# A change to a kernel

A Trainium2 kernel in raw Bass. Each change is traced through the code before it is run; then its result is given, and at the end why.

## The inputs

From the reference program:

~~~python
D_MODEL = 1024
BATCH = 1
SEQ = 1024
DEPTH = 1
HEAD_DIM = 64
MIX_WIDTH = D_MODEL
RWKV_WIDTH = 3 * D_MODEL // 8
LRU_WIDTH = D_MODEL // 4
SBA_WIDTH = MIX_WIDTH - RWKV_WIDTH - LRU_WIDTH
RWKV_HEADS = RWKV_WIDTH // HEAD_DIM
LRU_BLOCKS = LRU_WIDTH // HEAD_DIM
SBA_HEADS = SBA_WIDTH // HEAD_DIM
DECAY_RANK = 64
ICLR_RANK = 64
GATE_RANK = 128
RWKV_GN_EPS = 64e-5
CONV_WIDTH = 4
LRU_C = 8.0
SBA_BLOCK = 128
RWKV_COLS = 3 * RWKV_WIDTH + DECAY_RANK + ICLR_RANK + GATE_RANK
LRU_COLS = 2 * LRU_WIDTH
SBA_COLS = 3 * SBA_WIDTH
IN_COLS = RWKV_COLS + LRU_COLS + SBA_COLS
N_EXPERTS = 16
N_GROUPS = 4
EXPERTS_PER_GROUP = N_EXPERTS // N_GROUPS
TOP_K = 2
D_EXPERT = 512
MOE_BLOCK = 256
ALPHA = (2.0 * DEPTH) ** 0.25
BETA = (8.0 * DEPTH) ** -0.25
LN_EPS = 1e-5
RMS_EPS = 1e-6
kernel_name = 'hymba_rwkv7_rglru_stickbreak_grouped_moe'
~~~

The reference program's inputs, by name, type and shape:

~~~text
x: float32 [1, 1024, 1024]
w_in: float32 [1, 1024, 3072]
shift_mu: float32 [1, 1408]
rwkv_w0: float32 [1, 384]
rwkv_w_up: float32 [1, 64, 384]
rwkv_a0: float32 [1, 384]
rwkv_a_up: float32 [1, 64, 384]
rwkv_g_up: float32 [1, 128, 384]
rwkv_k_k: float32 [1, 384]
rwkv_k_a: float32 [1, 384]
rwkv_r_k: float32 [1, 384]
rwkv_ln_g: float32 [1, 384]
rwkv_ln_b: float32 [1, 384]
lru_conv_w: float32 [1, 4, 256]
lru_conv_b: float32 [1, 256]
lru_wa: float32 [1, 4, 64, 64]
lru_ba: float32 [1, 256]
lru_wx: float32 [1, 4, 64, 64]
lru_bx: float32 [1, 256]
lru_lambda: float32 [1, 256]
lru_norm_g: float32 [1, 256]
sba_norm_g: float32 [1, 384]
w_out: float32 [1, 1024, 1024]
ln1_g: float32 [1, 1024]
ln1_b: float32 [1, 1024]
ln2_g: float32 [1, 1024]
ln2_b: float32 [1, 1024]
router_w: float32 [1024, 16]
router_b: float32 [16]
exp_w_gate: float32 [1, 16, 1024, 512]
exp_w_up: float32 [1, 16, 1024, 512]
exp_w_down: float32 [1, 16, 512, 1024]
~~~

## The kernel

This version passes the check below. Parts that the changes do not touch are left out, as marked.

~~~python
import math
from contextlib import ExitStack
import concourse.bass as bass
from concourse import mybir
F32 = mybir.dt.float32
BF16 = mybir.dt.bfloat16
I32 = mybir.dt.int32
U32 = mybir.dt.uint32
U8 = mybir.dt.uint8
ALU = mybir.AluOpType
ACT = mybir.ActivationFunctionType
AX = mybir.AxisListType
D = 1024
S = 1024
P = 128
NT = S // P
KT = D // P
# ... lines 18 to 21 left out
RW_T, LRU_T, SBA_T = 11, 4, 6
RW_END = LRU_T + RW_T
CT = RW_T + LRU_T + SBA_T
V_COL = CT * P
IN_COLS = V_COL + SBA_W
HB = 512
# ... lines 28 to 33 left out
ROWS = S + P
NPE = E_N // 2
MAXR = 2 * S // C + NPE
def wait(e, sem, v):
    if v > 0:
        e.wait_ge(sem, v)
def layer_kernel(nc, t, out):
    ctx = ExitStack()
    with ctx:
# ... lines 43 to 54 left out
        restart = sb("restart", [P, S], BF16)
# ... lines 56 to 60 left out
        pc = sb("pc", [P, NPAIR, S // C])
        carry = sb("carry", [P, 2])
        RK = sb("RK", [P, RW_T + 6, S])
        RW = RK[:, 0:RW_T, :]
        KB = RK[:, RW_T:RW_T + 6, :]
        YT = sb("YT", [P, KT, S])
        SQ = sb("SQ", [P, 9, S])
        XS = sb("XS", [P, 12, S])
        TT = sb("TT", [P, 3, S])
# ... lines 70 to 77 left out
        V_CW, V_CB, V_BA, V_BX, V_LAM, V_LG = vcol(8), vcol(2), vcol(2), vcol(2), vcol(2), vcol(2)
        V_L1G, V_L1B = vcol(KT), vcol(KT)
        V_LAST = nvec[0]
        V_NMU, V_NKA = vcol(RW_T), vcol(3)
        V_C, V_NC, V_L1 = vcol(2), vcol(2), vcol(2)
        assert nvec[0] <= 96
        def v1(i):
            return vec[:, i:i + 1]
        PS = [ctx.enter_context(nc.psum_tensor(f"PS{i}", [P, 2 * HB], F32)) for i in range(4)]
        s_const = sem("consts_loaded")
        s_derived = sem("derived_consts_dve")
        s_lamc = sem("lambda_steps_act")
        s_masks = sem("masks_built_pool")
        s_masksd = sem("masks_built_dve")
        s_x = [sem(f"x_or_sums_loaded{i}") for i in range(NT)]
        s_w = [sem(f"w_in_loaded{i}") for i in range(4)]
        s_pp = sem("proj_in_psum")
        s_pa = sem("shift_kept_by_act")
        s_pd = sem("shift_done_by_dve")
        s_pe = sem("proj_copied_by_act")
        s_ts, s_ss = sem("x_sums_dve"), sem("weight_sums_pool")
        s_mp, s_me, s_md = sem("quarter_products_in_psum"), sem("quarters_copied_act"), sem("quarters_added_dve")
        s_ld, s_la, s_lp = sem("lru_dve"), sem("lru_act"), sem("lru_pe")
        s_rd, s_ra, s_rp = sem("rwkv_dve"), sem("rwkv_act"), sem("rwkv_pe")
        s_pq, s_pk, s_pz, s_pm = [sem(f"delta_{x}_in_psum") for x in ("products", "rows", "z", "level")]
        s_pt, s_pu, s_pw, s_pf = [sem(f"delta_{x}_in_psum") for x in ("inverse", "inverse_transposed", "wy", "fh")]
        s_pj, s_ps = [sem(f"delta_{x}_in_psum") for x in ("jg", "state")]
        s_px = sem("inverse_start_in_psum")
        s_ks = sem("keys_turned_pool")
        s_mk, s_tok, s_zc, s_m1 = [sem(f"delta_{x}") for x in ("products_masked", "rows_copied", "z_copied", "level_copied")]
        s_wy, s_hf, s_jg, s_st, s_so = [sem(f"delta_{x}") for x in ("wy_copied", "fh_added", "jg_copied", "state", "out")]
        s_mo, s_dec = sem("delta_rows_decayed"), sem("delta_decay_diagonals")
        s_wo, s_rc, s_op = sem("w_out_loaded"), sem("router_consts_loaded"), sem("mixed_in_psum")
        s_xr = [sem(f"x_rows_loaded{i}") for i in range(6)]
        s_n1d, s_n1a = sem("norm1_dve"), sem("norm1_act")
        s_x1p, s_x1t, s_lg = sem("residual_transposed"), sem("residualT_copied"), sem("raw_logits_in_psum")
        s_rtw, s_csp, s_csd = sem("router_weights_scaled"), sem("router_sums_in_psum"), sem("router_consts_dve")
        s_lgt, s_lgd = sem("logit_shift"), sem("logits_done")
        s_rpool, s_q, s_qd, s_qa, s_qp = [sem(f"router_{x}") for x in ("pool", "chain", "dve", "act", "pe")]
        s_tab = sem("block_table_ready")
        s_gh, s_gp, s_gates = sem("gate_one_hots"), sem("gates_in_psum"), sem("block_gates_ready")
        s_acc, s_put, s_gc = sem("sums_initialized"), sem("scatter_tokens_picked"), sem("block_gate_picked")
        s_hot, s_idp, s_idx, s_x1d = [sem(x) for x in ("dispatch_one_hots", "tokens_in_psum", "block_tokens", "x1_stored")]
        s_pick = sem("block_tokens_picked")
        s_third = [sem(f"weight_thirds_loaded{k}") for k in range(5)]
        s_xg, s_xgp, s_ta, s_td = sem("block_rows"), sem("block_transposed"), sem("xgT_act"), sem("xgT_dve")
        s_g1, s_u1, s_si, s_hd = sem("gate_in_psum"), sem("up_in_psum"), sem("silu_done"), sem("hidden_done")
        s_htp, s_htd, s_y1 = sem("hidden_transposed"), sem("hiddenT_copied"), sem("down_in_psum")
        s_hd2, s_htp2, s_hta = sem("hidden_done_2"), sem("hidden_transposed_2"), sem("hiddenT_copied_2_act")
        s_ya, s_yd, s_ys = sem("y_act"), sem("y_dve"), sem("y_stored")
        s_tick = [sem("sp_passed_wait"), sem("pool_passed_wait")]
        s_l2, s_n2a, s_out, s_scaled = sem("norm2_consts"), sem("norm2_act"), sem("out_stored"), sem("x1_scaled")
        s_f1, s_f2, s_f3, s_f4 = [sem(f"norm2_{x}") for x in ("moments_dve", "moments_act", "times_gain", "plus_bias")]
        s_init = sem("identities_set")
        s_tl, s_ul = sem("inverse_level"), sem("inverse_transposed_level")
        s_bz, s_bx, s_bv = sem("z_in_psum"), sem("attn_transposed"), sem("attn_v_in_psum")
        s_bc = sem("attn_carry_kept")
        s_bd, s_ba, s_bt, s_bo = sem("attn_dve"), sem("attn_act"), sem("attnT_copied"), sem("attn_out_copied")
        s_ns = sem("head_squares_act")
        s_na, s_np, s_nd = sem("head_norm_act"), sem("head_norm_pe"), sem("head_norm_dve")
        s_fm, s_fg, s_fq = [sem(f"rwkv_norm_{x}_in_psum") for x in ("means", "gates", "squares")]
        s_f1d, s_f2d, s_f3d, s_f4d = [sem(f"rwkv_norm_{x}") for x in ("centered", "scaled", "biased", "gated")]
        s_fa, s_fb, s_wo2 = sem("rwkv_norm_squared"), sem("rwkv_norm_root"), sem("w_out_late_loaded")
        const_loads = [(vec[:, 0:V_LAST], t["vecs"]), (w_up[:, :], t["lora_up"]), (g_up[:, :], t["g_up"]),
                       (lru_w[:, :, :, :], t["lru_w"])]
        CONSTS = 16 * len(const_loads)
        block = ctx.enter_context(nc.Block())
        def proj_sp(e):
            for ct in range(CT):
# ... lines 147 to 159 stand in the diff
        def weights_of(p):
            n = FIRST_PAIR + 2 * p
            a, b = [XS[:, 8 + (n + i) % 4, :] for i in range(2)]
            s1, s2, s4 = [WSUM[:, p % 2, i, :] for i in range(3)]
            return n, a[:, 0:HB], a[:, HB:S], b[:, 0:HB], b[:, HB:S], s1, s2, s4
        def pair_rows(p):
# ... lines 166 to 179 stand in the diff
                wait(e, s_w[(n + i) % 4], 16 * ((n + i) // 4 + 1))
            if p >= 2:
                wait(e, s_pp, n - 2)
            e.tensor_tensor(s1, b1, b2, ALU.add).then_inc(s_ss, 1)
            wait(e, s_ss, 4 * p + 1)
            e.tensor_tensor(s2, s1, a1, ALU.subtract).then_inc(s_ss, 1)
            wait(e, s_ss, 4 * p + 2)
            e.tensor_tensor(b1, a1, b1, ALU.subtract).then_inc(s_ss, 1)
            e.tensor_tensor(s4, a2, s2, ALU.subtract).then_inc(s_ss, 1)
        def quarter(p, i):
            q = 7 * p + i
            return PS[q // 2 % 2][:, q % 2 * HB:(q % 2 + 1) * HB]
        def pair_pe(e, p, after):
            n, a1, a2, b1, b2, s1, s2, s4 = weights_of(p)
            def product(i, left, right):
# ... lines 195 to 221 stand in the diff
            A, B = pair_rows(p)
            wait(e, s_mp, 5 * p + 1)
            wait(e, s_pd, r)
            e.copy(A[:, 0:HB], quarter(p, 0)).then_inc(s_me, 1)
            after(n)
            after(n + 1)
            if r >= 0:
                wait(e, s_derived, 1)
                wait(e, s_md, 7 * (p + 1))
                for i, x in enumerate((A, B)):
                    e.activation(RW[:, r + i, :], x, ACT.Identity, scale=v1(V_NMU + r + i)).then_inc(s_pa, 1)
        def pair_dve(e, p, after):
            n, r = FIRST_PAIR + 2 * p, FIRST_PAIR + 2 * p - LRU_T
            A, B = pair_rows(p)
            d0 = 7 * p
            def add(to, i, other):
# ... lines 238 to 248 stand in the diff
            wait(e, s_mp, 5 * p + 5)
            wait(e, s_md, d0 + 3)
            add(B[:, HB:S], 4, B[:, 0:HB])
            add(A[:, HB:S], 4, A[:, HB:S])
            after(n + 1)
            wait(e, s_pp, n + 1)
            wait(e, s_md, d0 + 5)
            add(B[:, 0:HB], 5, B[:, 0:HB])
            wait(e, s_pp, n + 2)
            add(A[:, HB:S], 6, A[:, HB:S])
            if r >= 0:
                for i, x in enumerate((A, B)):
                    wait(e, s_pa, r + i + 1)
                    e.scalar_tensor_tensor(RW[:, r + i, 1:S], x[:, 0:S - 1], v1(V_MU + r + i), RW[:, r + i, 1:S],
                                           ALU.mult, ALU.add).then_inc(s_pd, 1)
        def pair_at(n):
            p = (n - FIRST_PAIR) // 2
            return p if (n - FIRST_PAIR) % 2 == 0 and 0 <= p < PAIRS else None
        def paired(n):
            return FIRST_PAIR <= n < FIRST_PAIR + 2 * PAIRS
        def proj_free(e, n):
            m = n - 2
            if paired(m):
                wait(e, s_md, 7 * PAIRS - 1)
# ... lines 273 to 279 stand in the diff
            if n < CT:
                wait(e, s_w[n % 4], 16 * (n // 4 + 1))
                for half in range(2):
                    if half and paired(n - 2):
                        wait(e, s_md, 7 * PAIRS)
                    for kt in range(KT):
                        if n == 0 and half == 0:
                            wait(e, s_x[kt], 16)
                        m = e.matmul(acc[:, half * HB:(half + 1) * HB], XS[:, 8 + n % 4, kt * P:(kt + 1) * P],
                                     XS[:, kt, half * HB:(half + 1) * HB], start=kt == 0, stop=kt == KT - 1)
            else:
                i = n - CT
                if i == 0:
                    for k in range(1, 4):
                        wait(e, s_w[k], 16 * (CT // 4 + 1))
                wv = XS[:, 9:12, :].rearrange("p a b -> p (a b)").rearrange("p (k c) -> p k c", k=KT)
                for kt in range(KT):
                    m = e.matmul(acc[:, 0:SBA_W], XS[:, kt, i * P:(i + 1) * P], wv[:, kt, :],
                                 start=kt == 0, stop=kt == KT - 1)
            m.then_inc(s_pp, 1)
        def proj_act(e, n):
            wait(e, s_pp, n + 1)
            if n < LRU_T:
                e.copy(YT[:, 3 + n, :], PS[n % 2][:, :]).then_inc(s_pe, 1)
            elif n < RW_END:
                r = n - LRU_T
                wait(e, s_derived, 1)
                e.activation(RW[:, r, :], PS[n % 2][:, :], ACT.Identity, scale=v1(V_NMU + r)).then_inc(s_pa, 1)
            elif n < RW_END + NPAIR:
                e.mul(SQ[:, n - RW_END, :], PS[n % 2][:, :], HD ** -0.5).then_inc(s_pe, 1)
            elif n < CT:
                e.copy(SQ[:, n - RW_END, :], PS[n % 2][:, :]).then_inc(s_pe, 1)
            else:
                e.copy(SV[:, n - CT, :], PS[n % 2][:, 0:SBA_W]).then_inc(s_pe, 1)
        def proj_dve(e, r):
            wait(e, s_pa, r + 1)
            e.scalar_tensor_tensor(RW[:, r, 1:S], PS[(r + LRU_T) % 2][:, 0:S - 1], v1(V_MU + r), RW[:, r, 1:S],
                                   ALU.mult, ALU.add).then_inc(s_pd, 1)
        LD, LA, LP = 14, 12, 3
        def exp_ln(e):
            e.preload_act_table_set("natural_log_exp_and_others")
        def lru_bufs(u):
            return KB[:, 3 * u, :], KB[:, 3 * u + 1, :], KB[:, 3 * u + 2, :], TT[:, u, :], YT[:, 3 + u, :], YT[:, 5 + u, :]
        def lru_dve(e, u):
            A, B, Cc, Dd, G, X = lru_bufs(u)
            n = [u * LD]
            def step(ins):
                ins.then_inc(s_ld, 1)
                n[0] += 1
# ... lines 329 to 336 stand in the diff
                own()
                step(e.scalar_tensor_tensor(A[:, back:S], X[:, 0:S - back], v1(V_CW + 2 * (3 - back) + u),
                                            A[:, back:S], ALU.mult, ALU.add))
            yield
            wait(e, s_la, u * LA + 1)
            own()
            step(e.tensor_scalar(B, B, 0.044715, 1.0, ALU.mult, ALU.add))
            own()
            step(e.tensor_tensor(B, B, G, ALU.mult))
            wait(e, s_la, u * LA + 2)
            own()
            step(e.scalar_tensor_tensor(G, B, 1.0, G, ALU.add, ALU.mult))
            wait(e, s_la, u * LA + 4)
            own()
            step(e.tensor_tensor(Dd, Dd, A, ALU.mult))
            yield
            wait(e, s_la, u * LA + 5)
            own()
            step(e.tensor_scalar_max(B, B, 2.0 ** -62))
            wait(e, s_la, u * LA + 8)
            own()
            step(e.tensor_tensor(A, X, A, ALU.subtract))
            wait(e, s_la, u * LA + 9)
            own()
            step(e.tensor_tensor(Dd, Dd, A, ALU.mult))
            own()
            step(e.tensor_tensor_scan(A, Cc, Dd, 0.0, ALU.mult, ALU.add))
            own()
            step(e.scalar_tensor_tensor(A, G, 0.5, A, ALU.mult, ALU.mult))
            yield
            wait(e, s_la, u * LA + 12)
            own()
            step(e.scalar_tensor_tensor(G, A, v1(V_LG + u), B, ALU.mult, ALU.mult))
# ... lines 370 to 377 stand in the diff
                wait(e, s_la, u * LA + 1)
                e.activation(B, B, ACT.Tanh, scale=0.7978845608028654).then_inc(s_la, 1)
                wait(e, s_lp, u * LP + 1)
                wait(e, s_la, u * LA + 2)
                e.activation(Cc, PS[2][:, :], ACT.Sigmoid, bias=v1(V_BA + u)).then_inc(s_la, 1)
                wait(e, s_lp, u * LP + 2)
                wait(e, s_la, u * LA + 3)
                e.activation(Dd, PS[3][:, :], ACT.Sigmoid, bias=v1(V_BX + u)).then_inc(s_la, 1)
                wait(e, s_ld, u * LD + 7)
                wait(e, s_masksd, 1)
                wait(e, s_la, u * LA + 4)
                e.activation(B, Cc, ACT.Tanh, scale=v1(V_C + u)).then_inc(s_la, 1)
                return
            if part == 2:
                wait(e, s_lp, u * LP + 3)
                wait(e, s_la, u * LA + 10)
                e.activation(B, PS[2][:, :], ACT.Ln, scale=1.0 / HD, bias=consts[:, 0:1]).then_inc(s_la, 1)
                wait(e, s_la, u * LA + 11)
                e.activation(B, B, ACT.Exp, scale=-0.5).then_inc(s_la, 1)
                return
            exp_ln(e)
            wait(e, s_la, u * LA + 5)
            e.activation(Cc, Cc, ACT.Exp, scale=v1(V_NC + u)).then_inc(s_la, 1)
            wait(e, s_ld, u * LD + 9)
            wait(e, s_la, u * LA + 6)
            e.activation(A, B, ACT.Ln, bias=1.0).then_inc(s_la, 1)
            wait(e, s_la, u * LA + 7)
            e.activation(X, B, ACT.Ln, scale=2.0).then_inc(s_la, 1)
            wait(e, s_ld, u * LD + 10)
            wait(e, s_la, u * LA + 8)
            e.activation(A, A, ACT.Exp, scale=0.5).then_inc(s_la, 1)
            wait(e, s_ld, u * LD + 13)
            wait(e, s_la, u * LA + 9)
            e.activation(B, A, ACT.Square).then_inc(s_la, 1)
        def heads_sum(e, acc, src):
            for half in range(2):
                m = e.matmul(acc[:, half * HB:(half + 1) * HB], head_ones[:, :], src[:, half * HB:(half + 1) * HB],
                             start=True, stop=True)
            return m
        def lru_pe(e, u, part):
            A, B = lru_bufs(u)[0:2]
            if part < 2:
                if part == 0:
                    wait(e, s_masksd, 1)
                    wait(e, s_const, CONSTS)
                    wait(e, s_ld, u * LD + 4)
                    wait(e, s_la, (u - 1) * LA + 11 if u else 0)
                for half in range(2):
                    for b in range(2):
                        q = slice(b * HD, (b + 1) * HD)
                        m = e.matmul(PS[2 + part][q, half * HB:(half + 1) * HB], lru_w[q, part, u, :],
                                     A[q, half * HB:(half + 1) * HB], start=True, stop=True)
                m.then_inc(s_lp, 1)
                return
            wait(e, s_la, u * LA + 10)
            heads_sum(e, PS[2], B).then_inc(s_lp, 1)
        RD, RA, RP = 14, 8, 4
        def rw_bufs(g):
            T = [TT[:, i, :] for i in range(3)] if g != 1 else [YT[:, 5 + i, :] for i in range(3)]
            return T + [KB[:, g, :], KB[:, 3 + g, :], YT[:, g, :], RW[:, g, :], RW[:, 3 + g, :], RW[:, 6 + g, :]]
        def rw_pre_act(e):
            wait(e, s_pd, RW_T)
            e.activation(RW[0:HD, 9, :], RW[0:HD, 9, :], ACT.Tanh)
            e.activation(RW[:, 10, :], RW[:, 10, :], ACT.Sigmoid).then_inc(s_ra, 1)
        def rw_act(e, g, part):
            T1, T2, T3, K, B, Y, r, k, v = rw_bufs(g)
            a0, d0, p0 = g * RA + 1, g * RD, g * RP
            if part == 0:
                if g == 0:
# ... lines 447 to 474 left out
        def rw_dve(e, g):
# ... lines 476 to 490 left out
            step(e.tensor_tensor(T1, T2, T1, ALU.subtract))
# ... lines 492 to 512 left out
            step(e.tensor_copy(pc[:, g, :], T3[:, C - 1:S:C]))
# ... lines 514 to 555 left out
        def masks_dve(e):
# ... lines 557 to 566 left out
            step(e.memset(restart[:, 0:S:C], 0.0))
# ... lines 568 to 575 left out
            step(e.tensor_tensor(dff, jf, ip, ALU.subtract))
# ... lines 577 to 623 left out
        Eb = [lay(S) for _ in range(2)]
        ATb = [lay(S) for _ in range(2)]
        assert off[0] <= 12 * S
# ... lines 627 to 636 left out
        def mats_pool(e):
            for b in range(NB):
                tk, _ = tile_of(b)
                wait(e, s_rd, RD * NPAIR)
                if b == 0:
                    wait(e, s_pp, CT + NT)
# ... lines 643 to 674 left out
        def in_quarters(e, acc, product):
            for g, h, n, c, r, q in QUARTERS:
                to, left, right = product(g, h, n, c, r, q)
# ... lines 678 to 894 left out
                for _ in range(PIECES[k] - (lead if k == 0 else 0)):
                    piece(e, j)
                    j += 1
                if b == NB - 1:
                    beside(e, k)
        ITEMS = [(half, g) for half in range(2) for g in range(NPAIR)]
        def item(j):
            half, g = ITEMS[j]
            t = slice(half * HB, (half + 1) * HB)
            return g, t, KB[:, g, t], YT[:, g, t], TT[:, 1, (j % 2) * HB:(j % 2 + 1) * HB], RB(j % 2), RB(2 + j % 2)
        def rnorm_means(e, j):
            g, t, O, Y, x, bank, squares = item(j)
            wait(e, s_so, 2 * NB)
            wait(e, s_hf, NB)
            wait(e, s_f4d, j - 1)
            e.matmul(bank, head_ones[:, :], O, start=True, stop=True).then_inc(s_fm, 1)
        def rnorm_gates(e, j):
            g, t, O, Y, x, bank, squares = item(j)
            wait(e, s_f1d, j + 1)
            e.matmul(bank, g_up[:, g * P:(g + 1) * P], RW[:, 10, t], start=True, stop=True).then_inc(s_fg, 1)
            wait(e, s_jg, NB)
            wait(e, s_fa, j + 1)
            wait(e, s_f2d, j - 1)
            e.matmul(squares, head_ones[:, :], x, start=True, stop=True).then_inc(s_fq, 1)
        def rnorm_square(e, j):
            g, t, O, Y, x, bank, squares = item(j)
            wait(e, s_f1d, j + 1)
            wait(e, s_f2d, j - 1)
            e.activation(x, O, ACT.Square).then_inc(s_fa, 1)
        def rnorm_root(e, j):
            g, t, O, Y, x, bank, squares = item(j)
            wait(e, s_fq, j + 1)
            e.activation(x, squares, ACT.Ln, scale=1.0 / HD, bias=consts[:, 2:3]).then_inc(s_fb, 1)
            wait(e, s_fb, 2 * j + 1)
            e.activation(x, x, ACT.Exp, scale=-0.5).then_inc(s_fb, 1)
        def rnorm_center(e, j):
            g, t, O, Y, x, bank, squares = item(j)
            wait(e, s_fm, j + 1)
            e.scalar_tensor_tensor(O, bank, -1.0 / HD, O, ALU.mult, ALU.add).then_inc(s_f1d, 1)
        def rnorm_finish(e, j):
            g, t, O, Y, x, bank, squares = item(j)
            wait(e, s_f1d, j + 1)
            wait(e, s_fb, 2 * (j + 1))
            e.scalar_tensor_tensor(O, O, v1(V_LNG + g), x, ALU.mult, ALU.mult).then_inc(s_f2d, 1)
            wait(e, s_f2d, j + 1)
            e.scalar_tensor_tensor(Y, O, v1(V_LNB + g), Y, ALU.add, ALU.add).then_inc(s_f3d, 1)
            wait(e, s_f3d, j + 1)
            wait(e, s_fg, j + 1)
            e.tensor_tensor(Y, Y, bank, ALU.mult).then_inc(s_f4d, 1)
        Rl = TT[:, 0, :]
        SPANS = []
        for n in range(NPAIR * NT):
            i = n % NT // 2 if n % 2 == 0 else NT - 1 - n % NT // 2
            kv = (i + 1) * P
            cuts = [(HB, kv), (0, HB)] if kv > HB else [(0, kv)]
            SPANS += [(n, n // NT, i, lo, hi, lo == cuts[0][0], lo == 0) for lo, hi in cuts]
        NU = len(SPANS)
        BD, BA = 3, 2
        two = lambda x: x.rearrange("p (h c) -> p h c", h=2)
        Z, R2 = two(PS[0][:, :]), two(Rl)
        E2, AT2 = [two(x) for x in Eb], [two(x) for x in ATb]
        BETA2 = two(TT[:, 1, :])
        carried = [sum(1 + (x[4] - x[3] == P) for x in SPANS[:u] if not x[6]) for u in range(NU + 1)]
        heads = [(hh, slice(hh * HD, (hh + 1) * HD)) for hh in range(2)]
        def sba_pe(e, j):
            step = j % KINDS
            u = j // KINDS - (2, 3, 2, 0, 2)[step]
            if not 0 <= u < NU:
                return
# ... lines 964 to 970 stand in the diff
                    ins = e.matmul(Z[:, hh, 0:w], SQ[h, g, i * P:(i + 1) * P], SQ[h, 3 + g, lo:hi],
                                   start=True, stop=True)
                ins.then_inc(s_bz, 1)
                return
            if step in (0, 2):
                hh = step // 2
                wait(e, s_bd, BD * (u + 1))
                wait(e, s_bt, 2 * u + hh)
                for k in range(len(tiles)):
                    ins = e.transpose(PS[1][:, k * P:(k + 1) * P], E2[u % 2][:, hh, k * P:(k + 1) * P], ident[:, :])
                ins.then_inc(s_bx, 1)
                return
            half = (len(tiles) + 1) // 2
            if step == 4:
                wait(e, s_bt, 2 * u + 2)
                if first:
                    wait(e, s_bo, n)
            for k in (range(half) if step == 4 else range(half, len(tiles))):
                for hh, h in heads:
                    ins = e.matmul(PS[1][h, HB + (i % 4) * P:HB + (i % 4 + 1) * P],
                                   SV[:, tiles[k], g * P + hh * HD:g * P + (hh + 1) * HD],
                                   AT2[u % 2][:, hh, k * P:(k + 1) * P], start=first and k == 0,
                                   stop=last and k == len(tiles) - 1)
            if (step == 1) == (len(tiles) > 1):
                ins.then_inc(s_bv, 1)
        def sba_turned(e, u, hh):
            if 0 <= u < NU:
                w = SPANS[u][4] - SPANS[u][3]
                wait(e, s_bx, 2 * u + hh + 1)
                wait(e, s_bv, u - 1)
                e.copy(AT2[u % 2][:, hh, 0:w], PS[1][:, 0:w]).then_inc(s_bt, 1)
        def sba_act(e, j):
            step = j % KINDS
            if step in (0, 2):
                sba_turned(e, j // KINDS - 2, step // 2)
            u = j // KINDS - (3 if step == 2 else 0)
            if not 0 <= u < NU or step < 2:
                return
            n, g, i, lo, hi, first, last = SPANS[u]
            w = hi - lo
            if step == 2 and last:
                wait(e, s_bv, u + 1)
                e.copy(YT[:, 5 + g, i * P:(i + 1) * P], PS[1][:, HB + (i % 4) * P:HB + (i % 4 + 1) * P])\
                 .then_inc(s_bo, 1)
            if step == 3:
                wait(e, s_bz, u + 1)
                if u == 0:
                    wait(e, s_pp, CT + NT)
                wait(e, s_bx, 2 * (u - 1) if u > 1 else 0)
                e.activation(E2[u % 2][:, :, 0:w], Z[:, :, 0:w], ACT.Sigmoid, scale=-1.0).then_inc(s_ba, 1)
            if step == 4:
                wait(e, s_bd, BD * u)
                e.activation(BETA2[:, :, 0:w], Z[:, :, 0:w], ACT.Sigmoid).then_inc(s_ba, 1)
        def sba_scan(e, u, hh):
            n, g, i, lo, hi, first, last = SPANS[u]
            w = hi - lo
            keep, R = E2[u % 2][:, hh, 0:w], R2[:, hh, 0:w]
            wait(e, s_bd, BD * u)
            wait(e, s_bc, carried[u])
            if first:
                e.memset(R[:, w - 1:w], 0.0)
            else:
                e.tensor_copy(R[:, w - 1:w], carry[:, hh:hh + 1])
            wait(e, s_ba, BA * u + 1)
            if first:
                e.tensor_tensor_scan(R[:, 0:w - 1][:, ::-1], keep[:, 1:w][:, ::-1], begin[:, HB - w + 1:HB][:, ::-1],
                                     0.0, ALU.mult, ALU.max).then_inc(s_bd, 1)
            else:
                e.tensor_tensor_scan(R[:, 0:w - 1][:, ::-1], keep[:, 1:w][:, ::-1], keep[:, 1:w][:, ::-1],
                                     carry[:, hh:hh + 1], ALU.mult, ALU.min).then_inc(s_bd, 1)
# ... lines 1041 to 1120 left out
        rt_w = small(KT * E_N)
        rt_b = small(E_N)
        rt_bias, rt_sums, rt_const = small(KT * E_N), small(2 * E_N), small(2 * E_N)
# ... lines 1124 to 1185 left out
        def store_x1(e, i):
            wait(e, s_n1d, NORM_D * (i + 1))
            e.dma_start(x1d[i * P:(i + 1) * P, :], X1[:, i, :]).then_inc(s_x1d, 16)
            if i == 0:
                e.dma_start(x1d[S:ROWS, :], X1[:, i, :]).then_inc(s_x1d, 16)
        def mixed_sp(e):
            for k, kts in enumerate(((3, 4), (5, 6))):
                wait(e, s_bz, NU // NPAIR * (k + 1))
                for kt in kts:
                    e.dma_start(WO[kt], t["w_out"][kt]).then_inc(s_wo, 16)
            wait(e, s_bz, NU)
            wait(e, s_bv, NU)
            for kt in (7, 0, 1, 2):
                e.dma_start(WO[kt], t["w_out"][kt]).then_inc(s_wo2, 16)
# ... lines 1200 to 1221 left out
        def out_pe(e, i, halves=range(2), kts=OUT_KT):
            for half in halves:
                for kt in kts:
                    if i == 0 and half == 0 and kt == OUT_KT[0]:
# ... lines 1226 to 1228 left out
                    if i == 0 and half == 0 and kt == 5:
                        wait(e, s_nd, NPAIR - 1)
                    if i == 0 and half == 0 and kt == 7:
                        wait(e, s_nd, NPAIR)
                        wait(e, s_wo2, 16 * 4)
                    if i == 1 and half == 0 and kt == OUT_KT[0]:
                        wait(e, s_na, 2 * NPAIR)
                    if i >= 2 and half == 0 and kt == OUT_KT[0]:
                        wait(e, s_n1d, NORM_D * (i - 2) + 1)
                    if kt == 0:
                        wait(e, s_f4d, NPAIR if i < NT // 2 else 2 * NPAIR)
                    ins = e.matmul(PS[i % 2][:, half * HB:(half + 1) * HB], YT[:, kt, i * P:(i + 1) * P],
                                   WO[kt][:, half * HB:(half + 1) * HB], start=kt == OUT_KT[0], stop=kt == OUT_KT[-1])
# ... lines 1242 to 1358 left out
        def x1_transposes(e, i):
# ... lines 1360 to 1363 left out
            for kt in range(KT):
                ins = e.transpose(PS[2][:, kt * P:(kt + 1) * P], XR[i % 6][:, kt * P:(kt + 1) * P], ident[:, :])
# ... lines 1366 to 1368 left out
        def logits_pe(e, i):
# ... lines 1370 to 1372 left out
            for kt in range(KT):
                ins = e.matmul(raw_logits(i), X1T[:, kt * P:(kt + 1) * P], rt_w[:, kt * E_N:(kt + 1) * E_N],
                               start=kt == 0, stop=kt == KT - 1)
# ... lines 1376 to 1380 left out
        def router_weights_dve(e):
            by_kt = lambda x: x.rearrange("p (k e) -> p k e", e=E_N)
            wait(e, s_rc, 16 * 4)
            e.tensor_tensor(by_kt(rt_bias), by_kt(rt_w), over(vec[:, V_L1B:V_L1B + KT], E_N), ALU.mult).then_inc(s_rtw, 1)
            e.wait_ge(s_rtw, 1)
            e.tensor_tensor(by_kt(rt_w), by_kt(rt_w), over(vec[:, V_L1G:V_L1G + KT], E_N), ALU.mult).then_inc(s_rtw, 1)
# ... lines 1387 to 1430 left out
        assert roff[0] <= 3 * S
        def te(x):
            return x.rearrange("p (i e) -> p i e", e=E_N)
        def router_pool(e):
# ... lines 1435 to 1453 left out
            e.iota(row_trash, [[0, 1]], base=S + 1, channel_multiplier=1, allow_small_or_imprecise_dtypes=True)\
# ... lines 1455 to 1460 left out
        def router_dve(e):
# ... lines 1462 to 1470 left out
            TTo(te(lg), te(lg), over(c8[0], E_N), ALU.subtract).then_inc(s_qd, 1)
# ... lines 1472 to 1498 left out
            step(TTo(square(pm), square(k16), turned(k16), ALU.subtract))
# ... lines 1500 to 1532 left out
            step(TTo(r_sta, r_end, rounds, ALU.subtract))
# ... lines 1534 to 1564 left out
            step(TTo(gate_rest, both_gates, gate_bf[:, 0, :], ALU.subtract))
            step(e.tensor_copy(gate_bf[:, 1, :], gate_rest))
            step(TTo(gate_rest, gate_rest, gate_bf[:, 1, :], ALU.subtract))
# ... lines 1568 to 1643 left out
        def moe_sp(e):
# ... lines 1645 to 1676 left out
            for i in range(NT):
                e.dma_start(FIN[i], sums[i * P:(i + 1) * P, :]).then_inc(s_x[i], 16)
        def moe_pool(e):
            e.wait_ge(s_scaled, 1)
            e.dma_start(sums[S:ROWS, :], X1[:, 0, :]).then_inc(s_ys, 16)
# ... lines 1682 to 1703 left out
        def xg_transposes(e, half):
            for kt in range(half * KT // 2, (half + 1) * KT // 2):
                ins = e.transpose(PS[1][:, kt * P:(kt + 1) * P], Xg[:, kt * P:(kt + 1) * P], ident[:, :])
# ... lines 1707 to 1712 left out
        def moe_pe(e):
# ... lines 1714 to 1719 left out
            def body(i, pair):
# ... lines 1721 to 1725 left out
                for kt in range(KT):
                    ins = two_experts(e, PS[0][:, 0:HB], XgT[:, kt * P:(kt + 1) * P], n, kt * E_F, kt == 0, kt == KT - 1)
                ins.then_inc(s_g1, 1)
                e.wait_ge(s_third[(n + 1) % 5], third_loaded(n + 1))
                for kt in range(KT):
                    ins = two_experts(e, PS[0][:, HB:2 * HB], XgT[:, kt * P:(kt + 1) * P], n + 1, kt * E_F, kt == 0,
                                      kt == KT - 1)
# ... lines 1733 to 1809 left out
        def final_moments_dve(e, i):
            x, st, m = FIN[i], stats[:, i % 2, :], mv[:, i, :]
            wait(e, s_x[i], 32)
# ... lines 1813 to 1817 left out
        def final_moments_act(e, i):
            x, m, n = FIN[i], mv[:, i, :], i - BY_DVE
            wait(e, s_x[i], 32)
# ... lines 1821 to 1836 left out
        def final_apply(e, i):
            x, m = FIN[i], mv[:, i, :]
            wait(e, s_n2a, 2 * (i + 1))
            e.scalar_tensor_tensor(x, x, m[:, 0:1], LN2[0], ALU.subtract, ALU.mult).then_inc(s_f3, 1)
            wait(e, s_f3, i + 1)
            e.scalar_tensor_tensor(x, x, m[:, 2:3], LN2[1], ALU.mult, ALU.add).then_inc(s_f4, 1)
        def final_dve(e):
            e.wait_ge(s_l2, 32)
            for i in range(BY_DVE):
                final_moments_dve(e, i)
            for i in range(NT):
                final_apply(e, i)
        def final_act(e):
            for i in range(BY_DVE):
                final_root(e, i)
            for i in range(BY_DVE, NT):
                final_moments_act(e, i)
                final_root(e, i)
        def final_sp(e):
            for i in range(NT):
                wait(e, s_f4, i + 1)
                e.dma_start(out[0, i * P:(i + 1) * P, :], FIN[i]).then_inc(s_out, 16)
            e.wait_ge(s_out, 16 * NT)
        @block.sync
        def _(e):
            proj_sp(e)
            mixed_sp(e)
            moe_sp(e)
            final_sp(e)
        @block.gpsimd
        def _(e):
            masks_pool(e)
            for p in range(PAIRS):
                weight_sums(e, p)
            mats_pool(e)
            router_pool(e)
            moe_pool(e)
        LRU_AT = [LRU_T + 3 * u for u in range(2)]
        RW_AT = [RW_END + 2 * g for g in range(NPAIR)]
        PE_AFTER, ACT_AFTER, LRU_DVE_AFTER = {}, {RW_END - 1: [(rw_pre_act,)]}, {}
        for u, n in enumerate(LRU_AT):
            PE_AFTER[n] = [(lru_pe, u, 0), (lru_pe, u, 1)]
            PE_AFTER[n + 2] = [(lru_pe, u, 2)]
            for part in range(3):
                ACT_AFTER[n + part] = [(lru_act, u, part)]
                LRU_DVE_AFTER[n + part] = u
        for g, n in enumerate(RW_AT):
            for part in range(3):
                late = 2 if part == 2 and n + part >= CT else 0
                PE_AFTER.setdefault(n + part + late, []).append((rw_pe, g, part))
                ACT_AFTER.setdefault(n + part, []).append((rw_act, g, part))
        @block.scalar
        def _(e):
            lam_act(e)
            def after(n):
                for f, *args in ACT_AFTER.get(n, ()):
                    f(e, *args)
            for n in range(CT + NT):
                if pair_at(n) is not None:
                    pair_act(e, pair_at(n), after)
                elif not paired(n):
                    proj_act(e, n)
                    after(n)
            for b in range(NB):
                side_by_side(mats_act, sba_act, beside_act, e, b)
            after_delta_act(e)
            router_act(e)
            moe_act(e)
            exp_ln(e)
# ... lines 1906 to 1913 stand in the diff
                    next(lru[0])
                if n in LRU_DVE_AFTER:
                    next(lru[LRU_DVE_AFTER[n]], None)
                if n == LRU_AT[0] + 2:
                    next(lru[1])
            for p in range(PAIRS):
                pair_dve(e, p, after)
            for r in range(FIRST_PAIR + 2 * PAIRS - LRU_T, RW_T):
                proj_dve(e, r)
            for g in range(NPAIR):
                rw_dve(e, g)
            for b in range(NB):
                side_by_side(mats_dve, sba_dve, beside_dve, e, b, LEAD)
            after_delta_dve(e)
            router_dve(e)
            moe_dve(e)
            final_dve(e)
        @block.tensor
        def _(e):
            def after(n):
                for f, *args in PE_AFTER.get(n, ()):
                    f(e, *args)
            for n in range(CT + NT):
                if pair_at(n) is not None:
                    pair_pe(e, pair_at(n), after)
                elif not paired(n):
                    proj_pe(e, n)
                    after(n)
            for b in range(NB):
                side_by_side(mats_pe, sba_pe, beside_pe, e, b)
            after_delta_pe(e)
            router_pe(e)
            moe_pe(e)
def lay_out(inputs, np):
    f = {k: np.asarray(v) for k, v in inputs.items()}
    tiles = lambda a: a.reshape(-1, P).T
    vecs = [tiles(f[k]) for k in ("shift_mu", "rwkv_w0", "rwkv_a0", "rwkv_k_k", "rwkv_k_a", "rwkv_r_k", "rwkv_ln_g",
                                  "rwkv_ln_b", "sba_norm_g", "lru_conv_w", "lru_conv_b", "lru_ba", "lru_bx",
                                  "lru_lambda", "lru_norm_g", "ln1_g", "ln1_b")]
    w = f["w_in"][0].reshape(KT, P, IN_COLS)
    lru = np.stack([f[k][0].reshape(2, 2, HD, HD) for k in ("lru_wa", "lru_wx")])
    order = [*range(RW_T, RW_END), *range(RW_T), *range(RW_END, CT)]
    a = {
        "x": f["x"][0],
        "xT": f["x"][0].T.reshape(KT, P, S),
        "w_in": w[:, :, :V_COL].reshape(KT, P, CT, P).transpose(2, 1, 0, 3).reshape(CT, P, D)[order],
        "w_v": w[:, :, V_COL:].transpose(1, 0, 2).reshape(P, KT * SBA_W),
        "vecs": np.concatenate(vecs, axis=1),
        "lora_up": np.concatenate([f["rwkv_w_up"][0], f["rwkv_a_up"][0]], axis=0),
        "g_up": f["rwkv_g_up"][0],
        "lru_w": lru.transpose(2, 3, 0, 1, 4).reshape(P, 2, 2, HD),
        "w_out": f["w_out"][0].reshape(KT, P, D),
        "ln": np.stack([f[k][0] for k in ("ln1_g", "ln1_b", "ln2_g", "ln2_b")]),
        "router_w": f["router_w"].reshape(KT, P, E_N).transpose(1, 0, 2).reshape(P, KT * E_N),
        "router_b": f["router_b"].reshape(1, E_N),
        "w_gate": f["exp_w_gate"][0],
        "w_upx": f["exp_w_up"][0],
        "w_down": f["exp_w_down"][0],
    }
    return {k: np.ascontiguousarray(v) for k, v in a.items()}
def kernel(**inputs):
    import numpy as np
    import concourse.bacc as bacc
    from concourse.bass_utils import run_bass_kernel_spmd
    nc = bacc.Bacc("TRN2", target_bir_lowering=False, num_devices=1)
    arrays = {f"in_{k}": v for k, v in lay_out(inputs, np).items()}
    t = {k[3:]: nc.dram_tensor(k, v.shape, mybir.dt.from_np(v.dtype), kind="ExternalInput").ap()
         for k, v in arrays.items()}
    out = nc.dram_tensor("out", (1, S, D), F32, kind="ExternalOutput").ap()
# ... lines 1983 to 1985 left out
~~~

## The check

Each version is built for the chip and then run in the instruction-level simulator with its race detector on. The run must end, and the outputs must be finite and agree with the reference within bounds. A version can fail by a data race, a semaphore race, a deadlock, NaN or inf, wrong values, a read of memory that it has not written, or a refusal by the build. The simulator fills memory that was never written with NaN and refuses most reads of bytes that still belong to an earlier tile.

## Change 1, to the kernel above

~~~diff
--- before.py
+++ after.py
@@ -147,13 +147,13 @@
                 if ct >= 4:
                     wait(e, s_pp, ct - 3)
                 e.dma_start(XS[:, 8 + ct % 4, :], t["w_in"][ct]).then_inc(s_w[ct % 4], 16)
-                if ct == 0:
-                    for kt in range(KT):
+                if ct < 2:
+                    for kt in range(4 * ct, 4 * ct + 4):
                         e.dma_start(XS[:, kt, :], t["xT"][kt]).then_inc(s_x[kt], 16)
             for k in range(1, 4):
                 wait(e, s_pp, CT - 4 + k)
                 e.dma_start(XS[:, 8 + k, :], t["w_v"][:, (k - 1) * S:k * S]).then_inc(s_w[k], 16)
-        FIRST_PAIR, PAIRS, WHOLE = 2, 6, 2
+        FIRST_PAIR, PAIRS = 0, 7
         XSUM = [SQ[:, 2 * i:2 * i + 2, :].rearrange("p a b -> p (a b)").rearrange("p (k c) -> p k c", k=4) for i in range(4)]
         XQ = {(j, k): XS[:, 4 * j:4 * j + 4, k * HB:(k + 1) * HB] for j in range(2) for k in range(2)}
         WSUM = YT[:, 0:3, :].rearrange("p a b -> p (a b)").rearrange("p (s i c) -> p s i c", s=2, i=3)
@@ -166,14 +166,17 @@
             n = FIRST_PAIR + 2 * p
             return (YT[:, 3 + n, :], YT[:, 4 + n, :]) if n < LRU_T else (YT[:, 7, :], TT[:, 2, :])
         def x_sums(e):
-            for kt in range(KT):
-                wait(e, s_x[kt], 16)
-            e.tensor_tensor(XSUM[0], XQ[0, 1], XQ[0, 0], ALU.subtract).then_inc(s_ts, 1)
-            wait(e, s_ts, 1)
-            e.tensor_tensor(XSUM[1], XQ[1, 1], XSUM[0], ALU.subtract).then_inc(s_ts, 1)
-            e.tensor_tensor(XSUM[2], XQ[1, 1], XQ[0, 1], ALU.subtract).then_inc(s_ts, 1)
-            wait(e, s_ts, 2)
-            e.tensor_tensor(XSUM[3], XQ[1, 0], XSUM[1], ALU.subtract).then_inc(s_ts, 1)
+            for k in range(4):
+                wait(e, s_x[k], 16)
+                e.tensor_tensor(XSUM[0][:, k, :], XQ[0, 1][:, k, :], XQ[0, 0][:, k, :], ALU.subtract).then_inc(s_ts, 1)
+            for k in range(4):
+                wait(e, s_x[4 + k], 16)
+                wait(e, s_ts, 4 + k)
+                e.tensor_tensor(XSUM[1][:, k, :], XQ[1, 1][:, k, :], XSUM[0][:, k, :], ALU.subtract).then_inc(s_ts, 1)
+            for k in range(4):
+                e.tensor_tensor(XSUM[2][:, k, :], XQ[1, 1][:, k, :], XQ[0, 1][:, k, :], ALU.subtract).then_inc(s_ts, 1)
+            for k in range(4):
+                e.tensor_tensor(XSUM[3][:, k, :], XQ[1, 0][:, k, :], XSUM[1][:, k, :], ALU.subtract).then_inc(s_ts, 1)
         def weight_sums(e, p):
             n, a1, a2, b1, b2, s1, s2, s4 = weights_of(p)
             for i in range(2):
@@ -195,27 +198,33 @@
                 for k in range(4):
                     m = e.matmul(quarter(p, i), left[:, k * P:(k + 1) * P], right[:, k, :], start=k == 0, stop=k == 3)
                 return m
-            wait(e, s_pe, 1)
             wait(e, s_md, 7 * (p - 1) + 3)
-            for i in range(2):
-                wait(e, s_w[(n + i) % 4], 16 * ((n + i) // 4 + 1))
+            wait(e, s_w[n % 4], 16 * (n // 4 + 1))
+            if p == 0:
+                for k in range(4):
+                    wait(e, s_x[k], 16)
             product(0, a1, XQ[0, 0]).then_inc(s_mp, 1)
-            wait(e, s_ts, 4)
+            wait(e, s_md, 7 * (p - 1) + 5)
+            if p == 0:
+                for k in range(4, KT):
+                    wait(e, s_x[k], 16)
+            product(1, a2, XQ[1, 0]).then_inc(s_mp, 1)
+            after(n)
+            wait(e, s_w[(n + 1) % 4], 16 * ((n + 1) // 4 + 1))
+            wait(e, s_ts, 8)
             wait(e, s_ss, 4 * (p + 1))
-            wait(e, s_md, 7 * (p - 1) + 5)
-            product(1, s2, XSUM[1]).then_inc(s_mp, 1)
-            after(n)
-            wait(e, s_pe, 2)
             wait(e, s_md, 7 * (p - 1) + 6)
-            product(2, a2, XQ[1, 0]).then_inc(s_mp, 1)
+            product(2, s2, XSUM[1]).then_inc(s_mp, 1)
+            wait(e, s_ts, 12)
             wait(e, s_md, 7 * p)
             product(3, b1, XSUM[2]).then_inc(s_mp, 1)
             after(n + 1)
             wait(e, s_me, p + 1)
             product(4, s1, XSUM[0]).then_inc(s_mp, 1)
+            wait(e, s_ts, 16)
+            wait(e, s_md, 7 * p + 2)
+            product(5, b2, XSUM[3]).then_inc(s_pp, 1)
             wait(e, s_md, 7 * p + 1)
-            product(5, b2, XSUM[3]).then_inc(s_pp, 1)
-            wait(e, s_md, 7 * p + 2)
             product(6, s4, XQ[1, 1]).then_inc(s_pp, 1)
         def pair_act(e, p, after):
             n, r = FIRST_PAIR + 2 * p, FIRST_PAIR + 2 * p - LRU_T
@@ -238,11 +247,10 @@
                 e.tensor_tensor(to, quarter(p, i), other, ALU.add).then_inc(s_md, 1)
             after(n)
             wait(e, s_me, p + 1)
-            wait(e, s_mp, 5 * p + 2)
-            add(A[:, HB:S], 1, A[:, 0:HB])
             wait(e, s_mp, 5 * p + 3)
+            add(A[:, HB:S], 2, A[:, 0:HB])
             wait(e, s_md, d0 + 1)
-            add(A[:, 0:HB], 2, A[:, 0:HB])
+            add(A[:, 0:HB], 1, A[:, 0:HB])
             wait(e, s_mp, 5 * p + 4)
             wait(e, s_pd, r)
             add(B[:, 0:HB], 3, A[:, HB:S])
@@ -273,7 +281,7 @@
             elif LRU_T <= m < RW_END:
                 wait(e, s_pd, m - LRU_T + 1)
             elif m >= RW_END:
-                wait(e, s_pe, m - RW_END + WHOLE + 1)
+                wait(e, s_pe, m - RW_END + 1)
         def proj_pe(e, n):
             proj_free(e, n)
             acc = PS[n % 2]
@@ -329,8 +337,7 @@
                 return n[0]
             def own():
                 wait(e, s_ld, n[0])
-            wait(e, s_pe, WHOLE)
-            wait(e, s_md, 7)
+            wait(e, s_md, 14)
             own()
             step(e.tensor_scalar(A, X, v1(V_CW + 2 * 3 + u), v1(V_CB + u), ALU.mult, ALU.add))
             for back in range(1, 4):
@@ -370,8 +377,7 @@
         def lru_act(e, u, part):
             A, B, Cc, Dd, G, X = lru_bufs(u)
             if part == 0:
-                wait(e, s_pe, WHOLE)
-                wait(e, s_md, 7)
+                wait(e, s_md, 14)
                 wait(e, s_la, u * LA + 0)
                 e.activation(B, G, ACT.Square).then_inc(s_la, 1)
                 wait(e, s_ld, u * LD + 6)
@@ -964,7 +970,7 @@
             n, g, i, lo, hi, first, last = SPANS[u]
             tiles = range(lo // P, hi // P)
             if step == 3:
-                wait(e, s_pe, WHOLE + SBA_T + NT)
+                wait(e, s_pe, SBA_T + NT)
                 wait(e, s_ba, BA * u)
                 w = hi - lo
                 for hh, h in heads:
@@ -1906,8 +1912,8 @@
             final_act(e)
         @block.vector
         def _(e):
+            x_sums(e)
             masks_dve(e)
-            x_sums(e)
             lru = [lru_dve(e, u) for u in range(2)]
             def after(n):
                 if n == LRU_AT[0]:
~~~

### Trace

1. Hunks in order.
 - `proj_sp`: xT loads split, 0..3 after w_in 0 and 4..7 after w_in 1 (XS, `s_x`).
 - `FIRST_PAIR, PAIRS = 0, 7`; `WHOLE` goes.
 - `x_sums`: four ops become sixteen slices (SQ, `s_ts` up to 16).
 - `pair_pe`: products 1 and 2 swap, 5 and 6 swap their `s_md` waits, and the `s_pe` waits go (PS[0], PS[1], `s_mp`, `s_md`).
 - `pair_dve`: quarters 1 and 2 are added in the other order.
 - `proj_free`: `s_pe` count loses `WHOLE`.
 - `lru_dve`, `lru_act`: wait `s_md` 14.
 - `sba_pe`: `s_pe` count loses `WHOLE`.
 - Vector queue: `x_sums` before `masks_dve`.

2. Loads. ct=0 gives `range(0, 4)`, ct=1 gives `range(4, 8)`, so each `s_x[kt]` gets one 16. Product 0 of pair 0 reads XQ[0,0] (tiles 0..3) after four `s_x` waits; product 1 reads XQ[1,0] after the other four. Slot reuse: ct=4 waits `s_pp` 1, which product 5 of pair 0 raises. By then products 0 and 1 have read `a`, and PE has passed `wait(e, s_ss, 4 * (p + 1))`, so Pool has read it too. ct=5 waits `s_pp` 2, raised after the last read of `b`. The weight slots are covered.

3. `x_sums`, own-engine order. Loop 1 raises `s_ts` to 1..4. Loop 2 at k=0 waits 4, at k=3 waits 7. It needs XSUM[0] slice k, finished at k+1, so this read is covered. Loop 3 reads only x, whose loads were all waited for. Loop 4 reads `XSUM[1][:, k, :]`, finished at count 5+k: k=0 needs 5, k=1 needs 6, k=2 needs 7, k=3 needs 8. The highest wait that Vector has passed is 7. Is k=3 ordered after its producer? No Vector wait for 8 exists. Seven Vector ops stand between, and the Trainium skill's Vector page says that the drain alone does not make a same-engine read-after-write safe, yet that one intervening op removed the stale read in measurement. The bytes are therefore probably right, while a detector that needs a semaphore would report it. This is a possible race on SQ.

4. `pair_pe` against the banks. `quarter` gives q = 7p+i, and PS[q//2%2] half q%2 is bank q%4. Product i reuses the bank of i+3 of the previous pair, or of i-4 in its own. The new consumption order is quarter 0 by ACT (`s_me`), then `s_md` 7p+1 for quarter 2, +2 for quarter 1, +3 for quarter 3, +4 and +5 for quarter 4, +6 for quarter 5, +7 for quarter 6.
 - Product 0 needs the previous +3, product 1 the previous +5, product 2 the previous +6, product 3 the previous +7: waits `7 * (p - 1) + 3`, `+ 5`, `+ 6`, `7 * p` match.
 - Product 4 needs `s_me` p+1, product 5 needs 7p+2, product 6 needs 7p+1. All are present.
 Bank reuse between pairs is closed by those lines.

5. `pair_dve` sums. Quarter 2 now holds s2·XSUM[1] and is added to A's high half; quarter 1 holds a2·XQ[1,0] and is added to A's low half. These are the same sums as before. `wait(e, s_mp, 5 * p + 3)` covers products 1 and 2. The second add overwrites A low after `d0 + 1`, so the first add's read of A low has ended.

6. Pair schedule. Pairs start at n = 0, 2, ..., 12; n=14 is the only RWKV tile left to `proj_pe`. `pair_rows` gives YT 3,4 for pair 0 and YT 5,6 for pair 1, the buffers that `lru_bufs` names G and X. `s_md` 14 means that both pairs have finished, so the LRU waits are sufficient. The `after` hooks at n=4 and n=7 fall in pairs 2 and 3, with Vector running its hook before the adds of that pair. ACT copies A before its hook. No cycle appears. Pool waits `s_pp` n-2 for p≥2: p=2 waits 2, the end of pair 0, which held WSUM slot 0.

7. `s_pe` counts. With no whole LRU copies, the first increment comes at n=15. `m - RW_END + 1` gives 1 for m=15; `SBA_T + NT` is 14 for the attention. Both agree with `proj_act`. Whether an omitted line uses a literal count is not visible.

8. Exit from the pairs into `proj_pe`. n=14 has m=12, which is paired, so `proj_free` runs `wait(e, s_md, 7 * PAIRS - 1)`, here 48. Then half 0 writes PS[0][:, 0:512], bank 0, and only half 1 waits `7 * PAIRS` = 49. Which bank does each last quarter occupy? Pair 6 has q = 42..48. Product 4 is q=46, bank 2; product 5 is q=47, bank 3; product 6 is q=48: 48//2%2 = 0 and 48%2 = 0, so bank 0, the first half of PS[0].
 In the old code pair 5 ended with q=41, bank 1 (half 1 of PS[0]), and q=40 in bank 0. There, 41 for half 0 and 42 for half 1 were exact. The seventh pair moves the last quarter to half 0, while the waits stay as written.

9. Does another line order it? Vector's seventh add, `add(A[:, HB:S], 6, A[:, HB:S])`, reads bank 0 after `s_pp` n+2 = 14 and raises `s_md` to 49. At count 48 only quarter 5 has been consumed. PE's other wait for n=14 is `s_w[2]` at 64; that load was issued after `s_pp` 11, so it says nothing about this add. `PE_AFTER` has no entry at 13 and runs nothing there. The lines of `proj_free` are all printed, and no further wait stands in them.
 The first n=14 matmul may thus start with `start=True` into bank 0 once `s_md` is 48, exactly when Vector goes on to read that bank. The PSUM page says that a TensorE write and a VectorE read of one bank and quadrant at once is a collision that the hardware does not arbitrate. The overwritten quarter would also spoil RWKV tile 9.

10. n=15 uses PS[1], banks 2 and 3. m=13 gives the wait for 48, which covers quarters 4 and 5, and PE has passed 49 by then. That side is in order.

11. Weighing. The unsynchronised overwrite of quarter 48 in PS[0] is missing its ordering on every schedule. The slice-3 read of XSUM[1] without a wait for 8 is earlier in program order and would be the same kind of report. Wrong values could follow from the overwrite, but the detector should report the unordered access first. The forecast is a data race.

Verdict before the run: it fails with a data race (chance of passing: 4 in 100).

### Result

The version failed with a data race.

~~~text
RaceCondition: Single-core race (core 0)
READ(SQ) without proper synchronization with prior op WRITE(SQ) which is DVE instruction #8, but this READ is only synchronized with DVE instructions through #7.
Prior Instruction I-2546 : DVE TensorTensor wait:S[x_sums_dve]>=7 out=[dt.float32@SQ_set+3584:[[9216, 128], [1, 512]]] in=[dt.float32@XS_set+7680:[[12288, 128], [1, 512]], dt.float32@SQ_set+1536:[[9216, 128], [1, 512]]] op=AluOpType.subtract  update:S[x_sums_dve]++1
Current Instruction I-2554 : DVE TensorTensor out=[dt.float32@SQ_set+7680:[[9216, 128], [1, 512]]] in=[dt.float32@XS_set+7168:[[12288, 128], [1, 512]], dt.float32@SQ_set+3584:[[9216, 128], [1, 512]]] op=AluOpType.subtract  update:S[x_sums_dve]++1
~~~

## Trying a fix

Step 3 found it: #8 writes XSUM[1] slice 3 at SQ+3584, I-2554 reads it, and the highest wait passed is 7. Loop 4 must wait for 5+k. Steps 8 and 9 found a second fault: tile 14's first half needs `s_md` 49, not 48.

~~~diff
--- before.py
+++ after.py
@@ -177,4 +177,5 @@
                 e.tensor_tensor(XSUM[2][:, k, :], XQ[1, 1][:, k, :], XQ[0, 1][:, k, :], ALU.subtract).then_inc(s_ts, 1)
             for k in range(4):
+                wait(e, s_ts, 5 + k)
                 e.tensor_tensor(XSUM[3][:, k, :], XQ[1, 0][:, k, :], XSUM[1][:, k, :], ALU.subtract).then_inc(s_ts, 1)
         def weight_sums(e, p):
@@ -278,5 +279,5 @@
             m = n - 2
             if paired(m):
-                wait(e, s_md, 7 * PAIRS - 1)
+                wait(e, s_md, 7 * PAIRS)
             elif LRU_T <= m < RW_END:
                 wait(e, s_pd, m - LRU_T + 1)
~~~

Waits 5 to 8 match the four XSUM[1] producers, which stand earlier in Vector's queue, so they cannot deadlock. Waiting for 49 puts tile 14's first write after the read of quarter 48; Vector's seventh add needs only `s_pp` 14, which PE has already issued. The remaining risk is a left-out line, such as mask scratch overlapping SQ now that `x_sums` runs first. The printed counts agree, so a pass is likely. Chance of passing: 85 in 100.

The patched version passed the check.

The patched version passed, though it was not run on a chip. The wait for `5 + k` cures the reported read; at k = 0 to 2 it adds no order. The second hunk, not tested alone, holds tile 14's first write behind the last add, as that add's read of bank 0 requires, and leaves `if half and paired(n - 2)` redundant. Vector's queue also passes `s_me` 7, which ACT raises, before the seventh add; PE passed that same count before product 4 of pair 6, so the wait for 49 closes no cycle.

## Why change 1 failed

The deciding rule comes from the message: a Vector read of what an earlier Vector instruction wrote must be synchronized with that write, by a wait or an explicit drain. In the passing kernel `wait(e, s_ts, 2)` stood before the XSUM[3] op and covered the XSUM[1] write.

On a chip this pair is likely harmless. Seven Vector ops stand between, and the Trainium skill's VectorE page measured that one intervening op removed the stale read, though it calls the drain no fence for a read-after-write. So checker only, for this report.

The trace in hindsight. Step 3 decided it. Step 11 named the PSUM overwrite first but rightly noted that this read is earlier in program order; the run stopped at the SQ read.

Step 6 is false at "Vector running its hook before the adds of that pair": at n=7 it is `after(n + 1)`, after five of pair 3's seven adds. No harm follows.

Steps 8 and 9 hold on the banks and counts, but no run reported that second fault: the first message came before it, and the patched version mends both. Step 9 is false at "RWKV tile 9": quarter 6 is added to A, which for pair 6 goes to `RW[:, r + i, :]` with r = 12 - 4 = 8 and i = 0, so index 8; index 9 is B. Step 7 left a literal count open; the patched version's pass shows that none breaks the check.

To carry over. When one wide op is split into slices, recount each slice's completion against the highest value the reading engine has waited for before it reads that slice, same engine included. When a repeat count changes, recompute which PSUM half the last product leaves occupied.
